# A change to a kernel

A Trainium2 kernel in Tile. Each change is traced through the code before it is run; then its result is given, and at the end why.

## The inputs

From the reference program:

~~~python
D_MODEL = 1024
BATCH = 1
SEQ = 256
DEPTH = 2
EPS = 1e-6
ROPE_THETA = 10000.0
NEG_INF = -1e30
D_FF = 2816
N_BRANCH = 3
MIX_WIDTH = 512
MLA_HEADS = 8
MLA_Q_RANK = 256
MLA_KV_RANK = 128
MLA_NOPE = 64
MLA_ROPE = 32
MLA_V = 64
MLA_QK = MLA_NOPE + MLA_ROPE
ATTN_BLOCK_Q = 128
GDN_HEADS = 4
GDN_DK = 128
GDN_DV = 128
GDN_CONV = 4
GDN_CHUNK = 64
MOBA_HEADS = 8
MOBA_DH = 64
MOBA_BLOCK = 256
MOBA_TOPK = 3
MOBA_QCHUNK = 64
IN_SPLITS = (
    MLA_Q_RANK,
    MLA_KV_RANK,
    MLA_ROPE,
    GDN_HEADS * GDN_DK,
    GDN_HEADS * GDN_DK,
    GDN_HEADS * GDN_DV,
    GDN_HEADS,
    GDN_HEADS,
    GDN_HEADS * GDN_DV,
    3 * MOBA_HEADS * MOBA_DH,
    N_BRANCH * D_MODEL,
)
D_IN = sum(IN_SPLITS)
SC_GROUPS = 8
SC_WIDTH = 512
SC_WIDTH_CONV = 3
CF_GROUPS = 8
CF_WIDTH = 512
CF_WIDTH_CONV = 31
EV_IN = 3 * SC_WIDTH + 2 * CF_WIDTH
EV_OUT_IN = SC_WIDTH + CF_WIDTH
LRU_HEADS = 8
LRU_WIDTH = 512
LRU_BLOCK = LRU_WIDTH // LRU_HEADS
LRU_CONV = 4
LRU_C = 8.0
def setup_inputs(seed=0):
    out = dict(first_inputs(seed))
    for name, value in second_inputs(seed + 1).items():
        if name != "x":
            out[name + "_2"] = value
    return out
def setup_inputs(seed=0):
    import zlib
    import numpy as np
    out = dict(_drawn_inputs(seed))
    spreads = {}
    factors = {'ffa_norm': 2.938,
     'mla_cq_norm': 8.0,
     'mla_ckv_norm': 8.0,
     'mla_q_norm': 8.0,
     'mla_k_norm': 8.0,
     'gdn_out_norm': 4.845,
     'moba_q_norm': 8.0,
     'moba_k_norm': 8.0,
     'ffb_norm': 3.761,
     'ev_cf_conv_b_2': 20.542,
     'ev_cf_ln_g_2': 21.388,
     'ev_cf_ln_b_2': 64.0,
     'od_lru_conv_b_2': 200.0,
     'od_lru_ba_2': 200.0,
     'od_lru_bx_2': 200.0,
     'od_q_norm_g_2': 143.672,
     'od_k_norm_g_2': 154.743,
     'ffn_conv_b_2': 64.0,
     'mix_norm_g_2': 2.86,
     'ffn_norm_g_2': 8.0,
     'od_lru_wa_2': 47.504,
     'od_lru_wx_2': 29.104,
     'od_lru_lam_2': 48.304,
     'od_lru_conv_w_2': 8.0}
    for name, (base, spread) in spreads.items():
        noise = np.random.default_rng([zlib.crc32(name.encode()), seed]).standard_normal(out[name].shape)
        drawn = base * np.exp(spread * noise) if base else spread * noise
        out[name] = jnp.asarray(drawn.astype(out[name].dtype))
    for name, factor in factors.items():
        out[name] = (out[name] * factor).astype(out[name].dtype)
    return out
~~~

## The kernel

This version passes the check below. Parts that the changes do not touch are left out, as marked.

~~~python
from contextlib import ExitStack
import numpy as np
import concourse.bass as bass
import concourse.tile as tile
from concourse import mybir
from concourse._compat import with_exitstack
F32 = mybir.dt.float32
F32R = mybir.dt.float32r
I32 = mybir.dt.int32
AF = mybir.ActivationFunctionType
OP = mybir.AluOpType
AX = mybir.AxisListType.X
S, D, DFF = 256, 1024, 2816
KD, KF = D // 128, DFF // 128
EPS = 1e-6
NEG = -1e30
MAGIC = float(0x5F3759DF)
DILS = ((128, 1), (512, 4), (2048, 16))
# ... lines 19 to 25 stand in the diff
    return [[(c, c + 256)] for c in starts]
_FF_IN = _mixed(*(o + c * 256 for c in range(11) for o in (0, DFF)))
_OUT = _runs((0, D))
def _rows(chunks, *kts):
    cuts = [(sum(kts[:i]), k) for i, k in enumerate(kts)]
    return [(c, cut) for c in chunks for cut in cuts]
STREAMS = {
    "ffa_w_in": _rows(_FF_IN, 8),
    "ffa_w_out": _rows(_OUT, *DOWN_KT),
    "w_in": _rows([[(0, 416), (1952, 1960)]] + [[(c, c + 512)] for c in range(2472, 4008, 512)], 4, 4)
            + _rows(_runs((416, 1952), (1960, 2472), (4008, 7080)), 8),
    "mla_w_uq": _rows([[(0, 768)]], 2),
    "mla_w_ukv": _rows([[(0, 1024)]], 1),
    "w_branch": [([(c, c + 512)], (4 * n, 4)) for n in range(3) for c in (0, 512)],
    "w_out": _rows(_OUT, 8),
    "ffb_w_in": _rows(_FF_IN, 8),
    "ffb_w_out": _rows(_OUT, *DOWN_KT),
    "ev_w_in_2": _rows(_runs((0, 2560)), 8),
    "ev_w_out_2": [(c, (k, 4)) for k in (0, 4) for c in _OUT],
    "od_w_in_2": _rows(_runs((0, 1024)), 8)
                 + [x for c in range(1024, 3328, 768)
                    for x in _rows([[(c, c + 512)]], 4, 4) + _rows(_runs((c + 512, c + 768)), 8)],
    "od_w_out_2": [(c, (k, n)) for k, n in ((0, 4), (4, 2)) for c in _OUT],
    "ffn_w_gate_2": _rows(_runs((0, DFF)), 8),
    "ffn_w_up_2": _rows(_runs((0, DFF)), 8),
    "ffn_w_down_2": _rows(_OUT, *DOWN_KT),
}
W_MOBA, W_GDN, W_Z, W_GATES = 2, 8, 14, 16
def _pack(w, chunks):
    layers, n = w.shape[0], w.shape[-1]
    w = w.reshape(layers, -1, 128, n)
    parts = []
    for l in range(layers):
        for pieces, (k0, kk) in chunks:
            v = np.concatenate([w[l, k0:k0 + kk, :, a:b] for a, b in pieces], axis=2)
            parts.append(v.transpose(1, 0, 2).reshape(-1))
    return np.concatenate(parts)
def _lay_out_params(inp):
    cols = []
    def chan(a):
        a = np.asarray(a).reshape(-1, 128)
        cols.append(a.T)
    def taps(a):
        k, c = a.shape
        cols.append(a.reshape(k, c // 128, 128).transpose(2, 1, 0).reshape(128, -1))
    def row(a):
        cols.append(np.broadcast_to(np.asarray(a).reshape(1, -1), (128, np.asarray(a).size)))
    def pad(a):
        c = np.zeros((128, 1), np.float32)
        c[:a.size, 0] = a
        cols.append(c)
    at = {}
    def put(name, f, a):
        at[name] = sum(c.shape[1] for c in cols)
        f(a)
    put("ffa_norm0", chan, inp["ffa_norm"][0])
    put("first", chan, inp["ffa_norm"][1])
    at["ffa_norm1"] = at["first"]
    for l in range(2):
        for nm in ("mix_norm", "ffb_norm", "mla_cq_norm", "mla_ckv_norm"):
            put(f"{nm}{l}", chan, inp[nm][l])
        for nm in ("mla_q_norm", "mla_k_norm"):
            put(f"{nm}{l}", pad, inp[nm][l])
            put(f"{nm}_rope{l}", row, inp[nm][l][64:96])
        for nm in ("moba_q_norm", "moba_k_norm", "gdn_a_log", "gdn_dt_bias"):
            put(f"{nm}{l}", row, inp[nm][l])
        put(f"gdn_conv{l}", taps, inp["gdn_conv"][l])
# ... lines 93 to 99 left out
    swapped = np.asarray(inp["ev_cf_conv_w_2"][0])[TAPS_HERE:TAPS_PE]
# ... lines 101 to 112 left out
def _constants():
# ... lines 114 to 116 left out
    def put(name, a):
        at[name] = sum(c.shape[1] for c in cols)
        cols.append(np.asarray(a, f).reshape(128, -1))
# ... lines 120 to 143 left out
def _all(gen):
    while True:
        try:
            next(gen)
        except StopIteration as e:
            return e.value
def _mix(main, fill, ratio):
    due = 0.0
    while True:
# ... lines 153 to 157 left out
        while due >= 1:
            due -= 1
            next(fill, None)
def _weave(*gens):
    gens = list(gens)
    while gens:
# ... lines 164 to 170 left out
def _chain(*gens):
    for g in gens:
        for _ in g:
            yield
class _Net:
# ... lines 176 to 180 left out
        ps = bass.MemoryType.PSUM
# ... lines 182 to 197 left out
    def ps(self, name="pm"):
# ... lines 199 to 201 left out
    def chunk(self, name, i, between=None):
        nc = self.nc
        if (name, i) in self.early:
            return self.early.pop((name, i))
        chunks = [(kt, sum(b - a for a, b in cols)) for cols, (_, kt) in STREAMS[name]]
# ... lines 207 to 216 left out
        step = WPIECE // cols
        for k0 in range(0, kt, step):
            kk = min(step, kt - k0)
            m = kk * cols
            if between is not None:
                between(k0)
                nc.sync.dma_start(out=st[:, k0 * cols:k0 * cols + m], in_=src(k0 * cols, m))
            s = st[:, k0 * cols:k0 * cols + m]
            hi = self.whl.tile([128, WPIECE], F32R, tag="whi", name="whi")
            lo = self.whl.tile([128, WPIECE], F32R, tag="wlo", name="wlo")
            self.hi = nc.scalar.activation(hi[:, :m], s, AF.Copy).ins
            nc.vector.tensor_tensor(lo[:, :m], s, hi[:, :m].bitcast(F32), op=OP.subtract)
            v = lambda t: t[:, :m].rearrange("p (k c) -> p k c", k=kk)
            pieces.append((k0, kk, v(hi), v(lo)))
        return pieces
    def lazy(self, name, i):
        nc = self.nc
        chunks = [(kt, sum(b - a for a, b in cols)) for cols, (_, kt) in STREAMS[name]]
        off = sum(128 * kt * cols for kt, cols in chunks[:i])
        kt, cols = chunks[i]
        step = WPIECE // cols
        got = []
        def load():
            got.append(self.wst.tile([128, WMAX], F32, tag="st", name="st"))
            nc.sync.dma_start(out=got[0][:, :kt * cols], in_=bass.AP(
                tensor=self.w[name].tensor, offset=off, ap=[[kt * cols, 128], [1, kt * cols]]))
        def part(k0):
            def high():
                kk = min(step, kt - k0)
                m = kk * cols
                src = got[0][:, k0 * cols:k0 * cols + m]
                hi = self.whl.tile([128, WPIECE], F32R, tag="whi", name="whi")
                lo = self.whl.tile([128, WPIECE], F32R, tag="wlo", name="wlo")
                nc.scalar.activation(hi[:, :m], src, AF.Copy)
                v = lambda t: t[:, :m].rearrange("p (k c) -> p k c", k=kk)
                def low():
                    nc.vector.tensor_tensor(lo[:, :m], src, hi[:, :m].bitcast(F32), op=OP.subtract)
                return (k0, kk, v(hi), v(lo)), low
            return high
        return load, [part(k0) for k0 in range(0, kt, step)]
# ... lines 257 to 261 left out
    def train(self, calls):
        last = None
        for out, a, b, kw in calls:
            if last is None:
                last = self.nc.tensor.matmul(out, a, b, **kw).ins
            else:
                with self.tc.issue_after(last):
                    last = self.nc.tensor.matmul(out, a, b, **kw).ins
    def split(self, hi, lo, src, scale=None):
        nc = self.nc
        if scale is None:
            nc.scalar.activation(hi, src, AF.Copy)
            nc.vector.tensor_tensor(lo, src, hi.bitcast(F32), op=OP.subtract)
        else:
            nc.scalar.activation(hi, src, AF.Copy, scale=scale)
            nc.vector.scalar_tensor_tensor(lo, src, scale, hi.bitcast(F32), op0=OP.mult, op1=OP.subtract)
    def rsqrt(self, v, n, name="rs"):
# ... lines 279 to 284 left out
        for _ in range(3):
# ... lines 286 to 305 left out
    def rows(self, cols, name):
# ... lines 307 to 333 left out
    def stats(self, row=True):
# ... lines 335 to 344 left out
        if row:
            self.R = self.rows(self.rc, "R")
    def xs(self, k):
        return self.xh[:, k, :], self.xl[:, k, :]
    def gather_T(self, p, xs, pieces, first, last, col=0, blocks=2):
        for k0, kk, hi, lo in pieces:
            for b in range(blocks):
                c = slice(col + b * 128, col + (b + 1) * 128)
                for k in range(kk):
                    self.mm3(p[:, b * S:(b + 1) * S], (hi[:, k, c], lo[:, k, c]), xs(k0 + k),
                             first == k0 + k and b == 0, last == k0 + k, skip_group_check=True)
                yield
    def gather_pair(self, ps, xx, pieces, first, last):
        mm = self.nc.tensor.matmul
        for k0, kk, hi, lo in pieces:
            for b, p in enumerate(ps):
                c = slice(b * 128, (b + 1) * 128)
                for k in range(kk):
                    x = xx[:, k0 + k - first]
                    mm(p, hi[:, k, c], x.rearrange("p e s -> p (e s)"), start=first == k0 + k, stop=False,
                       skip_group_check=True)
                    mm(p[:, S:], lo[:, k, c], x[:, 0, :], start=False, stop=last == k0 + k, skip_group_check=True)
    def proj_pair(self, name, i, get, nm):
        ps = [get(nm) for _ in range(2)]
        self.gather_pair(ps, self.xx, self.chunk(name, i), 0, KD - 1)
        return ps
    def gather_nat(self, p, xs, pieces, first, last, cols):
        for k0, kk, hi, lo in pieces:
            for t in range(2):
                for k in range(kk):
                    x = [a[:, t * 128:(t + 1) * 128] for a in xs(k0 + k)]
                    self.mm3(p[:, t * cols:(t + 1) * cols], x, (hi[:, k, :], lo[:, k, :]),
                             first == k0 + k and t == 0, last == k0 + k, skip_group_check=True)
                yield
    def proj_T(self, name, i, nm="pp"):
        p = self.pa(nm)
        yield from self.gather_T(p, self.xs, self.chunk(name, i), 0, KD - 1)
        return p
    def proj_nat(self, name, i, cols, nm="pn"):
        p = self.pa(nm)
        yield from self.gather_nat(p, self.xs, self.chunk(name, i), 0, KD - 1, cols)
        return p
    def wide_nat(self, name, i, cols, nm="pn"):
        ps = [self.pa(nm) for _ in range(2)]
        for j in range(2):
            for k0, kk, hi, lo in self.chunk(name, i + j):
                for t in range(2):
                    for k in range(kk):
                        m = 4 * j + k0 + k
                        x = [a[:, t * 128:(t + 1) * 128] for a in self.xs(m)]
                        self.mm3(ps[t][:, :cols], x, (hi[:, k, :], lo[:, k, :]), m == 0, m == KD - 1)
# ... lines 396 to 399 left out
    def residual(self, gain, name, layer, kts, xs, scale=None):
# ... lines 401 to 403 left out
        for c in range(4):
            pair = not callable(xs) and c < 3
            p = [self.pa("pr") for _ in range(2)] if pair else self.pa("pr")
            k0 = 0
            for j, kk in enumerate(kts):
                pieces = self.chunk(name, (layer * 4 + c) * len(kts) + j)
                if pair:
                    self.gather_pair(p, xs, pieces, -k0, sum(kts) - 1 - k0)
                else:
                    parts = xs if callable(xs) else lambda k: (xs[:, k, 0, :], xs[:, k, 1, :])
                    _all(self.gather_T(p, lambda k: parts(k0 + k), pieces, -k0, sum(kts) - 1 - k0))
                k0 += kk
# ... lines 416 to 439 left out
    def start(self, gain, weights):
# ... lines 441 to 446 left out
        first = self.pat["first"]
        dma(out=self.P[:, :first], in_=self.params[:, :first])
# ... lines 449 to 451 left out
        first_hi = self.hi
        self.early[weights[1]] = self.chunk(*weights[1])
        dma(out=self.C, in_=self.consts[:, :self.cat["dil0"]])
        dma(out=self.P[:, first:], in_=self.params[:, first:])
# ... lines 456 to 461 left out
    def ffn(self, gate, up, down, layer, scale, gain, conv=None):
        nc = self.nc
        v2 = lambda a: a.rearrange("p (b s) -> p b s", b=2)
        with ExitStack() as ctx:
            big = ctx.enter_context(self.tc.tile_pool(name="ffg", bufs=1))
            wk = ctx.enter_context(self.tc.tile_pool(name="ffw", bufs=2))
# ... lines 468 to 476 left out
            for c in range(11):
# ... lines 478 to 480 left out
                else:
                    pg = _all(self.proj_T(*gate(c), "pg"))
                if c == 0:
                    pu = _all(self.proj_T(*up(c), "pu"))
# ... lines 485 to 515 left out
    def attend_p(self, at, T, sc, nsc):
        nc = self.nc
        L = [self.ps("pL") for _ in T]
# ... lines 519 to 523 left out
        for e in range(2):
# ... lines 525 to 540 left out
            prs.append(pr)
        return prs
    def attend_o(self, at, prs, vs, po):
        nc = self.nc
        PT = []
        for pr in prs:
# ... lines 547 to 549 left out
            PT.append(at.tile([128, 384], F32, tag="PT", bufs=2, name="PT"))
# ... lines 551 to 580 left out
    def rope(self, at, x, heads, d, tabs, t):
# ... lines 582 to 584 left out
        m1, m2 = (self.work(at, heads * d).rearrange("p (h d) -> p h d", h=heads) for _ in range(2))
# ... lines 586 to 589 left out
    def rope_tables(self, pool, gain, d, name):
        out = []
        for nm in ("cos", "sin"):
# ... lines 593 to 595 left out
            out.append(t)
        return out
    def mixer(self, l, gain):
        pool = lambda ctx, name, bufs, **kw: ctx.enter_context(
            self.tc.tile_pool(name=name, bufs=bufs, reuse_waits="tile", **kw))
        with ExitStack() as ctx:
# ... lines 602 to 606 left out
            with ExitStack() as c2:
# ... lines 608 to 621 left out
                with ExitStack() as c3:
# ... lines 623 to 630 left out
                    _all(m)
# ... lines 632 to 643 left out
                _all(f2)
            with ExitStack() as c2:
# ... lines 646 to 651 left out
                us = tiles("us")
# ... lines 653 to 660 left out
                with self.tc.manual_schedule(engines={mybir.EngineType.PE}):
                    with ExitStack() as c3:
# ... lines 663 to 665 left out
                        _all(side)
                        _mix(self.gdn_solve(out, us, M), rest, 1.65)
                    cr.close()
                    with ExitStack() as c3:
                        brs[1] = _mix(self.gdn_scan(big, pool(c3, "mxj", 2), scal, out, us, got["sz"], vq), rest, 1.5)
                    _all(rest)
            with ExitStack() as c2:
# ... lines 673 to 675 left out
                _all(self.merge(l, big, mg, 1, got["gate1"], brs[1], (mh, ml)))
                self.residual(gain, "w_out", l, (8,), lambda k: (mh[:, k, :], ml[:, k, :]))
    def gates(self, l, big, out, n, c):
# ... lines 679 to 685 left out
        out.append(th)
    def merge(self, l, big, mg, n, gate, br, last=None):
        nc = self.nc
        for c in range(2):
            pieces = self.chunk("w_branch", 6 * l + 2 * n + c)
            ps = [self.pa("pb") for _ in range(2)]
            for piece in pieces:
                for b in range(2):
                    _all(self.gather_T(ps[b], lambda k: (br[0][:, k, :], br[1][:, k, :]), [piece], 0, 3, col=256 * b))
                    yield
            for b in range(2):
# ... lines 697 to 704 left out
                (nc.gpsimd if last is None else nc.vector).tensor_tensor(v, v, g, op=OP.add)
                if last is not None:
                    self.split(last[0][:, m:m + 2, :], last[1][:, m:m + 2, :], v, 0.5)
    def branch_out(self, big):
        return [big.tile([128, 4, S], F32R, tag=f"br{e}", bufs=2, name=f"br{e}") for e in "hl"]
    def mla_c(self, l, big):
        nc = self.nc
        csb = big.tile([128, 2, 424], F32, name="csb")
        ps = _all(self.wide_nat("w_in", 28 * l, 424, "pc"))
# ... lines 714 to 719 left out
    def mla_qkv(self, l, at, tmp, csb, q, kn, kv):
# ... lines 721 to 731 left out
        for _ in range(3):
# ... lines 733 to 752 left out
        ps = [[self.ps("pq") for h in range(2)] for t in range(2)]
        for k0, kk, hi, lo in self.chunk("mla_w_uq", l):
            for t in range(2):
                for h in range(2):
                    c = slice(h * 384, (h + 1) * 384)
                    self.mm3(ps[t][h][:, :384], cs(k0, t), (hi[:, 0, c], lo[:, 0, c]), k0 == 0, k0 == 1)
# ... lines 759 to 860 left out
    def gdn_gates(self, l, gp, csb):
# ... lines 862 to 876 left out
        for _ in range(2):
# ... lines 878 to 930 left out
    def gdn_keys(self, gk, at, raw, Dn, beta):
# ... lines 932 to 935 left out
        for t in range(2):
            p = self.transposes("pgk", lambda h: raw[:, h, t * 128:(t + 1) * 128])
            kr.append(gk.tile([128, 512], F32, name=f"kr{t}"))
# ... lines 939 to 950 left out
        for t in range(2):
            p = self.ps("pA")
            self.inner(p, raw, raw, t)
            A.append(gk.tile([128, 256], F32, name=f"A{t}"))
# ... lines 955 to 972 left out
    def gdn_rest(self, out, wk, raw, scal, Dt, kr, rs, vq):
# ... lines 974 to 998 left out
        for t in range(2):
# ... lines 1000 to 1002 left out
            qd.append(wk.tile([128, 512], F32, name=f"qd{t}"))
# ... lines 1004 to 1066 left out
    def gdn_solve(self, out, us, M):
# ... lines 1068 to 1070 left out
        for t in range(2):
            pw = [self.ps("pw") for _ in range(2)]
# ... lines 1073 to 1084 left out
            nc.scalar.activation(us[t], p, AF.Copy)
            yield
    def gdn_scan(self, big, wk, scal, out, us, sz, vq):
# ... lines 1088 to 1113 left out
        for c in range(4):
# ... lines 1115 to 1119 left out
            if c > 0:
# ... lines 1121 to 1124 left out
                nc.vector.tensor_tensor(vn[wr, :], us[t][wr, :], po[wr, :], op=OP.subtract)
                yield
            else:
                vn = us[t]
# ... lines 1129 to 1141 left out
                cc = slice(h * 128, (h + 1) * 128)
                mm(po[orow, cc], qkT[t][wr, h * 64:h * 64 + 64], vn[wr, cc],
                   start=(c == 0 and h == 0), stop=True, skip_group_check=True)
            nc.scalar.activation(on[orow, :], po[orow, :], AF.Copy)
            yield
            if c == 1:
                ons = [norm(0, on)]
            if c == 2:
                yield
                finish(0, ons[0])
        r = norm(1, on)
        for _ in range(4):
            yield
        finish(1, r)
        yield
        return oh, ol
    def gdn_z(self, l, big, wk):
        nc = self.nc
        sz = big.tile([128, 4, S], F32, name="sz")
        g = self.par(f"gdn_out_norm{l}", 1)
        for c in range(2):
            p = yield from self.proj_T("w_in", 28 * l + W_Z + c, "pz")
            v = sz[:, 2 * c:2 * c + 2, :]
            nc.vector.tensor_tensor(v, p.rearrange("p (b s) -> p b s", b=2), self.Rb(), op=OP.mult)
            th = wk.tile([128, 2, S], F32, tag="gth", name="zt")
            nc.scalar.activation(th, v, AF.Tanh, scale=0.5)
            nc.vector.scalar_tensor_tensor(v, th, 1.0, v, op0=OP.add, op1=OP.mult)
            nc.vector.tensor_scalar(v, v, g, 0.5, op0=OP.mult, op1=OP.mult)
        return sz
    def diagonals(self, pool):
        nc = self.nc
        n, here, there = 4 * TAPS, TAPS_HERE, TAPS_PE - TAPS_HERE
        self.cw = pool.tile([128, n], F32, name="cw")
        nc.scalar.activation(self.cw, self.par("cf_conv", n), AF.Copy, scale=0.5)
        cs = pool.tile([128, 4 * there], F32, name="cws")
        nc.scalar.activation(cs, self.par("cf_swap", 4 * there), AF.Copy, scale=0.5)
        eye = pool.tile([128, 64], F32, name="eye2")
        half = lambda c: slice(64 * c, 64 * c + 64)
        for c in range(2):
            nc.gpsimd.tensor_copy(eye[half(c), :], self.ident[half(c), half(c)])
        self.dg = pool.tile([128, 4, TAPS_PE, 64], F32, name="dg")
        for b in range(4):
            for k0, m, w in ((0, here, self.cw[:, TAPS * b:TAPS * b + here]), (here, there, cs[:, there * b:there * (b + 1)])):
                nc.gpsimd.tensor_tensor(self.dg[:, b, k0:k0 + m, :], eye.unsqueeze(1).to_broadcast([128, m, 64]),
                                        w.unsqueeze(2).to_broadcast([128, m, 64]), op=OP.mult)
    def even(self, gain):
        nc = self.nc
        v2 = lambda a: a.rearrange("p (b s) -> p b s", b=2)
        half = lambda c: slice(64 * c, 64 * c + 64)
        ET = mybir.EngineType
        with ExitStack() as ctx:
            big = ctx.enter_context(self.tc.tile_pool(name="evb", bufs=1))
            wk = ctx.enter_context(self.tc.tile_pool(name="evw", bufs=2))
            ctx.enter_context(self.tc.manual_schedule(engines={ET.PE, ET.DVE, ET.Activation}))
            yh = big.tile([128, 8, S], F32R, name="yh")
            yl = big.tile([128, 8, S], F32R, name="yl")
            ys = lambda k: (yh[:, k, :], yl[:, k, :])
            u, us = (big.tile([128, 4, S + TAPS - 1], F32, name=n) for n in ("u", "us"))
            nc.gpsimd.memset(u[:, :, 0:TAPS - 1], 0.0)
            cv = big.tile([128, 4, S], F32, name="cv")
            sq = big.tile([128, 4, S], F32, name="sq")
            RR = big.tile([128, S], F32, name="RR")
            hn = big.tile([128, 8], F32, name="hn")
            CW = lambda b, k: self.cw[:, TAPS * b + k:TAPS * b + k + 1]
            T2 = lambda n: wk.tile([128, 2, S], F32, tag=n, name=n)
            tt, stt = nc.vector.tensor_tensor, nc.vector.scalar_tensor_tensor
# ... lines 1208 to 1213 stand in the diff
                    cost, part = todo.pop(0)
                    spent[0] -= cost
                    part()
                if not todo:
                    spent[0] = 0.0
            names = [("ev_w_in_2", i) for i in (6, 8, 7, 9, 2, 4, 0, 3, 5, 1)] + [("ev_w_out_2", i) for i in range(8)]
            stream = []
            for name, i in names:
                load, parts = self.lazy(name, i)
                stream += [(load if k == 0 else None, part) for k, part in enumerate(parts)]
            ready = []
            at = [0]
            def high():
                if at[0] < len(stream):
                    load, part = stream[at[0]]
                    at[0] += 1
                    if load:
                        load()
                    piece, low = part()
                    ready.append(piece)
                    return low
                return lambda: None
            def step(p, xs, first, last, us=1.6):
                _all(self.gather_T(p, xs, [ready.pop(0)], first, last))
                low = high()
                pump(us)
                low()
            def proj(nm):
                p = got[nm] = self.pa("p" + nm[0])
                return [lambda: step(p, self.xs, 0, KD - 1)] * 2
            def row():
                self.R = self.rows(self.rc, "R")
            def gate(c):
                def z():
                    got["z"] = T2("z")
                    tt(got["z"], v2(got[f"g{c}"]), self.Rb(), op=OP.mult)
                    nc.scalar.activation(got["z"], got["z"], AF.Tanh, scale=0.5)
                def a():
                    got["ua"] = T2("ua")
                    tt(got["ua"], v2(got[f"a{c}"]), self.Rb(), op=OP.mult)
                def out():
                    b = slice(2 * c, 2 * c + 2)
                    stt(u[:, b, TAPS - 1:], got["z"], 1.0, got["ua"], op0=OP.add, op1=OP.mult)
                    for e in range(2):
                        nc.scalar.dma_start(out=us[half(e), b, :], in_=u[half(1 - e), b, :])
                    for m in (2 * c, 2 * c + 1):
                        nc.scalar.activation(cv[:, m, :], u[:, m, TAPS - 1:], AF.Identity, scale=CW(m, TAPS - 1),
                                             bias=self.par("cf_b", 1, m))
                return (0.6, z), (0.6, a), (0.6, out)
            def taps(c):
                def tap(m, k):
                    return lambda: stt(cv[:, m, :], u[:, m, k:k + S], CW(m, k), cv[:, m, :], op0=OP.mult, op1=OP.add)
                return [(0.4, tap(m, k)) for k in range(TAPS_PE, TAPS - 1) for m in (2 * c, 2 * c + 1)]
            def train(b):
                if b % 2 == 0:
                    got["pcv", b] = [self.ps("pcv") for _ in range(2)]
                ps, e = got["pcv", b - b % 2], b % 2
                for i in range(TAPS_HERE):
                    for x, k in ((0, i), (1, TAPS_HERE + i)):
                        for r in range(2):
# ... lines 1274 to 1280 stand in the diff
                return [(0.6, one(r)) for r in range(2)]
            def scaled(c):
                def part():
                    got["t1"] = T2("t1")
                    tt(got["t1"], v2(got[f"c{c}"]), self.Rb(R=RR), op=OP.mult)
                return 0.6, part
            def short(c):
                def cx():
                    got["cx"] = wk.tile([128, 2, S + 2], F32, tag="cx", name="cx")
                    nc.gpsimd.memset(got["cx"][:, :, 0:2], 0.0)
                    tt(got["cx"][:, :, 2:], v2(got[f"x{c}"]), got["t1"], op=OP.mult)
                    got["cs"] = T2("cs")
                    for b in range(2):
                        nc.scalar.activation(got["cs"][:, b, :], got["cx"][:, b, 2:], AF.Copy,
                                             scale=self.par("sc_conv", 1, 3 * (2 * c + b) + 2))
                def tap(b, k):
                    def part():
                        o = got["cs"][:, b, :]
                        stt(o, got["cx"][:, b, k:k + S], self.par("sc_conv", 1, 3 * (2 * c + b) + k), o, op0=OP.mult, op1=OP.add)
                        if (b, k) == (1, 0):
                            nc.gpsimd.tensor_tensor(got["cs"], got["cs"], self.Rb(), op=OP.mult)
                    return part
                return [(0.6, cx)] + [(0.4, tap(b, k)) for k in (1, 0) for b in range(2)]
            def gated(c):
                def y():
                    got["y"] = T2("y")
                    tt(got["y"], v2(got[f"b{c}"]), got["cs"], op=OP.mult)
                    nc.scalar.activation(yh[:, 2 * c:2 * c + 2, :], got["y"], AF.Copy)
                def low():
                    tt(yl[:, 2 * c:2 * c + 2, :], got["y"], yh[:, 2 * c:2 * c + 2, :].bitcast(F32), op=OP.subtract)
                return (0.6, y), (0.6, low)
            def mean():
                pm = self.ps("pmean")
                for k in range(4):
                    nc.tensor.matmul(pm[:, :S], self.ones, cv[:, k, :], start=(k == 0), stop=(k == 3))
                def less():
                    m = wk.tile([128, S], F32, tag="mean", name="mean")
# ... lines 1318 to 1324 stand in the diff
                    for k in range(4):
                        nc.tensor.matmul(p[:, t:t + 1], sq[:, k, t * 128:(t + 1) * 128], self.ones[:, 0:1],
                                         start=(k == 0), stop=(k == 3))
                def root():
# ... lines 1329 to 1335 stand in the diff
                    nc.tensor.matmul(p[:, t * 128:(t + 1) * 128], got["r"][:, t:t + 1].to_broadcast([128, 128]),
                                     self.ident, start=True, stop=True)
                def copy():
                    got["RL"] = self.nrm.tile([128, S], F32, tag="R", bufs=2, name="RL")
                    nc.vector.tensor_copy(got["RL"], p[:, :S])
                def norm(b):
                    def part():
                        vv = cv[:, b:b + 2, :]
                        tt(vv, vv, self.Rb(R=got["RL"]), op=OP.mult)
                        th = got["th", b] = T2("th")
                        for e in range(2):
                            nc.scalar.activation(th[:, e, :], cv[:, b + e, :], AF.Tanh, scale=hn[:, b + e:b + e + 1],
                                                 bias=hn[:, 4 + b + e:5 + b + e])
                        for m in (b, b + 1):
                            nc.vector.tensor_scalar(cv[:, m, :], cv[:, m, :], self.par("ln_g", 1, m),
                                                    self.par("ln_b", 1, m), op0=OP.mult, op1=OP.add)
                    return part
                def out(b):
                    def part():
                        th = got["th", b]
                        stt(th, th, 1.0, cv[:, b:b + 2, :], op0=OP.add, op1=OP.mult)
                        nc.scalar.activation(yh[:, 4 + b:6 + b, :], th, AF.Copy, scale=0.5)
                        stt(yl[:, 4 + b:6 + b, :], th, 0.5, yh[:, 4 + b:6 + b, :].bitcast(F32), op0=OP.mult, op1=OP.subtract)
                    return part
                add((0.4, copy), (1.4, norm(0)), (1.4, norm(2)), (1.4, out(0)), (1.4, out(2)))
            lows = [high() for _ in range(2)]
            for low in lows:
                low()
            nc.vector.tensor_scalar(hn, self.par("ln_g", 8), 0.5, None, op0=OP.mult)
            a0, a1 = proj("a0")
            a0()
            self.stats(row=False)
            a1()
            row()
            g0, g1 = proj("g0")
            g0()
            add(gate(0)[1], (0.4, lambda: tt(RR, self.R, self.R, op=OP.mult)))
            g1()
            add(gate(0)[0], gate(0)[2])
            a0, a1 = proj("a1")
            a0()
            add(*taps(0))
            a1()
            g0, g1 = proj("g1")
            g0()
            train(0)
            todo.insert(0, gate(1)[1])
            g1()
            todo.insert(0, gate(1)[0])
            train(1)
            todo.insert(0, gate(1)[2])
            c0, c1 = proj("c0")
            c0()
            add(*join(0), *taps(1))
            c1()
            todo.insert(0, scaled(0))
            x0, x1 = proj("x0")
            x0()
            x1()
            todo[:0] = short(0)
            train(2)
            b0, b1 = proj("b0")
            b0()
            b1()
            todo[:0] = gated(0)
            train(3)
            add(*join(1))
# ... lines 1403 to 1428 stand in the diff
                    self.update(gain, c - 1, ps[c - 1])
            self.update(gain, 3, ps[3])
    def odd(self, gain):
        nc = self.nc
        v2 = lambda a: a.rearrange("p (b s) -> p b s", b=2)
        with ExitStack() as ctx:
            big = ctx.enter_context(self.tc.tile_pool(name="odb", bufs=1))
            wk = ctx.enter_context(self.tc.tile_pool(name="odw", bufs=2))
            yh = big.tile([128, 6, S], F32R, name="yh")
            yl = big.tile([128, 6, S], F32R, name="yl")
            wa, wx = (big.tile([128, 4, 128], F32, name=nm) for nm in ("wa", "wx"))
            for w, src in ((wa, self.lru[0]), (wx, self.lru[1])):
                nc.gpsimd.memset(w, 0.0)
                for e in range(2):
                    nc.scalar.dma_start(out=w[64 * e:64 * e + 64, :, 64 * e:64 * e + 64],
                                        in_=src[0, e::2].rearrange("h i j -> i h j"))
            dil = big.tile([128, 1152], F32, name="dil")
            nc.scalar.dma_start(out=dil, in_=self.consts[:, self.cat["dil0"]:])
            xc = big.tile([128, 4, S], F32, name="xc")
            hs = big.tile([128, 4, S], F32, name="lh")
            qT, kT, q, k, v = (big.tile([128, 3, 2, S], F32, name=nm) for nm in ("qT", "kT", "q", "k", "v"))
            gqk = big.tile([128, 1], F32, name="gqk")
            nc.vector.scalar_tensor_tensor(gqk, self.par("od_q_norm_g_2", 1), 0.125, self.par("od_k_norm_g_2", 1),
                                           op0=OP.mult, op1=OP.mult)
            ys = lambda k: (yh[:, k, :], yl[:, k, :])
            def lru_x():
                ps = []
                for c in range(2):
                    ps.append((yield from self.proj_T("od_w_in_2", c, "plx")))
                self.stats()
                return ps
            def lru_conv(c, p):
                z = wk.tile([128, 2, S + 3], F32, tag="lz", name="lz")
                nc.gpsimd.memset(z[:, :, 0:3], 0.0)
                nc.vector.tensor_tensor(z[:, :, 3:], v2(p), self.Rb(), op=OP.mult)
                W = lambda m, k: self.par("lru_conv", 1, 4 * m + k)
                for b in range(2):
                    m = 2 * c + b
                    nc.scalar.activation(xc[:, m, :], z[:, b, 3:], AF.Identity, scale=W(m, 3),
                                         bias=self.par("lru_conv_b", 1, m))
                for k in (2, 1, 0):
                    for b in range(2):
                        m = 2 * c + b
                        nc.vector.scalar_tensor_tensor(xc[:, m, :], z[:, b, k:k + S], W(m, k), xc[:, m, :],
                                                       op0=OP.mult, op1=OP.add)
                yield
            def qkv(i, z):
                ss = self.tiny.tile([128, 24], F32, tag="ss24", bufs=2, name="ssd")
                for g in range(3):
                    if g == 0:
                        ps = yield from self.wide_nat("od_w_in_2", 4 + 3 * i, 512, "pd")
                        for t in range(2):
                            nc.scalar.activation(z[:, 0:2, t, :], v2(ps[t]), AF.Copy, scale=self.rc[:, t:t + 1])
                    elif g == 2:
                        p = yield from self.proj_nat("od_w_in_2", 6 + 3 * i, 256, "pd")
                        self.nat_heads(z[:, g], p, 256)
                    if i == 2:
                        continue
                    junk = wk.tile([128, 512], F32, tag="junk", name="junk")
                    nc.scalar.activation(junk, z[:, g].rearrange("p t c -> p (t c)"), AF.Square)
                    nc.vector.reduce_sum(ss[:, 8 * g:8 * g + 8], junk.rearrange("p (a d) -> p a d", d=64), axis=AX)
                if i == 2:
                    return
                nc.vector.tensor_scalar(ss, ss, 1.0 / 64, EPS, op0=OP.mult, op1=OP.add)
                r = self.rsqrt(ss, 24, "rd")
                for g in range(3):
                    zz = z[:, g].rearrange("p t (h d) -> p (t h) d", h=4)
# ... lines 1496 to 1523 left out
            def lru_out():
                for c in range(2):
                    ps.append(self.pa("pr"))
                    yield from self.gather_T(ps[c], ys, self.chunk("od_w_out_2", c), 0, 5)
            px = _all(lru_x())
# ... lines 1529 to 1532 left out
            _all(turned)
            _all(core)
            turned = turn(1, k, kT)
            _mix(lru_gate(), turned, 0.5)
            _all(turned)
# ... lines 1538 to 1540 left out
            _all(fill)
            self.norm_begin(gain)
            for c in range(4):
                if c > 1:
                    ps.append(self.pa("pr"))
                    _all(self.gather_T(ps[c], ys, self.chunk("od_w_out_2", c), 0, 5))
                _all(self.gather_T(ps[c], lambda k: ys(4 + k), self.chunk("od_w_out_2", 4 + c), -4, 1))
                self.update(gain, c, ps[c])
    def dil_attn(self, wk, dil, qT, kT, v, yh, yl, PTs, values):
        nc = self.nc
        spans = (slice(0, 384), slice(384, 1152))
        rows = [slice(64 * e, 64 * e + 64) for e in range(2)]
        def first(j, out):
            T = lambda nm: self.tiny.tile([128, 4], F32, tag=f"d{nm}", name=f"d{nm}")
            pr = [wk.tile([128, 1152], F32, tag="dpr", bufs=4, name="dpr") for _ in range(2)]
            mx, sm = [T("mx") for _ in range(2)], [T("sm") for _ in range(2)]
            for i, (gs, t, n) in enumerate((((0, 1, 2), 0, 128), ((0, 1), 1, 256), ((2,), 1, 256))):
                L = [self.ps(f"pdL{i}") for _ in range(2)]
                self.train([(L[e][:, a * n:(a + 1) * n], qT[rows[e], g, j, t * 128:(t + 1) * 128],
                             kT[rows[e], g, j, 0:n], dict(start=True, stop=True))
# ... lines 1561 to 1576 left out
            out.append(pr)
        prs = []
        yield from first(0, prs)
        for j in range(2):
            if j == 0:
                yield from first(1, prs)
            PT = {}
# ... lines 1584 to 1591 left out
            _all(values)
            po = self.ps("pdo")
            self.train([(po[rows[e], q], v[:, g, t, (2 * j + e) * 64:(2 * j + e + 1) * 64], PT[g, e][:, c],
# ... lines 1595 to 1703 left out
~~~

## The check

Each version is built for the chip and then run in the instruction-level simulator with its race detector on. The run must end, and the outputs must be finite and agree with the reference within bounds. A version can fail by a data race, a semaphore race, a deadlock, NaN or inf, wrong values, a read of memory that it has not written, or a refusal by the build. The simulator fills memory that was never written with NaN and refuses most reads of bytes that still belong to an earlier tile. Tile gives a tile its slot at its first write; tiles of one tag take their slots in the order in which the code first writes them, while other ready work may be reordered; a deadlock over slots is found when the kernel is built. The race detector takes semaphore waits and drains, with what follows from them, as order. Queue order serves between TensorE's matmuls and transposes, except in the row-tile case below; on another engine it does not order a compute instruction's write after an earlier compute instruction's read, whatever the distance. It also counts as data races, when nothing orders them, two engines on one PSUM bank and 32-partition quadrant, reads included; two matmuls from different row tiles of one tiling mode into one bank and quadrant; and two Pool instructions in which different Q7 cores both read or both write the same 16 partitions, the cores being counted from each operand's start partition. A wait on an engine's compute instruction covers its earlier compute instructions. Most reads of SBUF or PSUM bytes last written under another tensor's name are refused, padding included.

## Change 1, to the kernel above

~~~diff
--- before.py
+++ after.py
@@ -19,7 +19,7 @@
 DOWN_KT = (8, 7, 7)
 WMAX = 2048
 WPIECE = 1024
-TAPS, TAPS_HERE, TAPS_PE = 31, 10, 20
+TAPS, TAPS_HERE, TAPS_PE = 31, 9, 18
 def _runs(*spans):
     return [[(c, c + 256)] for a, b in spans for c in range(a, b, 256)]
 def _mixed(*starts):
@@ -1208,6 +1208,9 @@
             todo, got, spent = [], {}, [0.0]
             def add(*parts):
                 todo.extend(parts)
+            def drain():
+                while todo:
+                    pump(todo[0][0])
             def pump(us):
                 spent[0] += us
                 while todo and spent[0] >= 0.5 * todo[0][0]:
@@ -1274,7 +1277,7 @@
                             nc.tensor.matmul(ps[r][half(r ^ x), e * S:(e + 1) * S], self.dg[half(r), b, k, :],
                                              (us if x else u)[half(r), b, k:k + S], start=(i == 0),
                                              stop=(i == TAPS_HERE - 1), skip_group_check=True)
-                pump(4.0)
+                pump(3.6)
             def join(c):
                 def one(r):
                     return lambda: tt(cv[:, 2 * c:2 * c + 2, :], cv[:, 2 * c:2 * c + 2, :], v2(got["pcv", 2 * c][r]), op=OP.add)
@@ -1318,7 +1321,7 @@
                     nc.scalar.activation(m, pm[:, :S], AF.Copy, scale=1.0 / 512)
                     tt(cv, cv, m.unsqueeze(1).to_broadcast([128, 4, S]), op=OP.subtract)
                     nc.scalar.activation(sq, cv, AF.Square)
-                add((1.2, less))
+                todo.insert(0, (1.2, less))
             def var():
                 p = self.ps("pvar")
                 for t in range(2):
@@ -1329,7 +1332,7 @@
                     v = self.tiny.tile([128, 2], F32, tag="vms", name="vln")
                     nc.vector.tensor_scalar(v, p[:, 0:2], 1.0 / 512, EPS, op0=OP.mult, op1=OP.add)
                     got["r"] = self.rsqrt(v, 2, "rln")
-                add((2.4, root))
+                todo.insert(0, (2.4, root))
             def scale_rows():
                 p = self.ps("prow")
                 for t in range(2):
@@ -1403,26 +1406,25 @@
             c0, c1 = proj("c1")
             c0()
             c1()
-            todo.insert(0, scaled(1))
+            todo.append(scaled(1))
+            drain()
+            mean()
             x0, x1 = proj("x1")
             x0()
+            var()
             x1()
-            add(*short(1))
+            todo[:0] = short(1)
             b0, b1 = proj("b1")
             b0()
-            mean()
+            scale_rows()
             b1()
             todo[:0] = gated(1)
-            pump(2.0)
-            var()
             self.norm_begin(gain)
             ps = []
             for c in range(4):
                 ps.append(self.pa("pr"))
                 step(ps[c], ys, 0, 7)
-                if c == 1:
-                    scale_rows()
-            pump(9.0)
+            drain()
             for c in range(4):
                 step(ps[c], lambda k: ys(4 + k), -4, 3, 0.0)
                 if c > 0:
~~~

### Trace

1. Hunks in order.
- Constants: `TAPS_HERE` 10 to 9 and `TAPS_PE` 20 to 18. Touches tiles `cws` and `dg`, the `cf_swap` columns, the `train` and `taps` loops.
- `drain()`: a new host loop over `todo` and `pump`.
- `train`: `pump(4.0)` becomes `pump(3.6)`.
- `mean` and `var`: `less` and `root` go to the front of `todo`.
- Tail: `scaled(1)` is appended and drained. `mean()` moves before x1, `var()` between its halves, `scale_rows()` between b1's halves. `short(1)` goes to the front. `pump(2.0)` goes, `pump(9.0)` becomes `drain()`. Touches `cv`, `sq`, `yh`, `yl` and the banks pmean, pvar, prow, pr.

2. Are all 31 taps still covered once? `train` runs i = 0..8 with k = i and k = 9 + i, so 0..17. `taps` has `range(TAPS_PE, TAPS - 1)` = 18..29, and `out` gives 30 through `CW(m, TAPS - 1)`. In `diagonals`, here = 9 and there = 9; `dg` is [128, 4, 18, 64], filled at 0..8 from `cw` and 9..17 from `cs`. The host slice `[TAPS_HERE:TAPS_PE]` gives 9 rows, matching `4 * there` columns. The line that puts `cf_swap` is left out. Coverage holds on what is printed, and the tiles shrink.

3. Do the shorter trains upset PSUM? `start=(i == 0)` and `stop=(i == TAPS_HERE - 1)` follow the constant. Bank `ps[r]` takes only rows `half(r)`, so one row tile per bank. For x = 0 and 1 the outputs are `half(r ^ x)`, different quadrants. At odd b the start clears bits only, not the data of columns 0..255, as the Trainium skill's PSUM page states; the even train is complete by then. Sound.

4. Can `drain` loop for ever? Each call adds `todo[0][0]` > 0 to `spent[0]`, and a part runs once it reaches half its cost. A negative balance is repaid in a few passes. No printed part adds to `todo` without end, so it terminates.

5. The queue by hand, as parts are traced only when popped. After g0's second half `todo` is empty; a1's first half runs z and out of `gate(0)`, so u blocks 0, 1 exist. `taps(0)` adds 24 parts of 0.4. a1's second half runs 4 (20 left), g1's first 4 (16), `train(0)` with 3.6 runs 9 (7). `gate(1)[1]` goes in front; g1's second half runs it and two or three taps. `train(1)` runs z and all remaining taps, and the queue empties. `gate(1)[2]` runs in c0's first half, so u blocks 2, 3 are written before `train(2)`.

6. Middle: `join(0)` and 24 `taps(1)` are added. c0's second half runs both joins and one tap (23). x0's halves run `scaled(0)` and about 6 or 7 taps. `train(2)` runs all five parts of `short(0)` and some taps; b0's halves run 8 more, leaving about 5. `gated(0)` goes in front and `train(3)` runs both its parts and the rest. Thus yh blocks 0, 1 are written. c1's first half runs `join(1)`. The shift from 4.0 to 3.6 leaves every producer before its consumer.

7. Does `mean()` read a finished cv? After c1 the queue holds only `scaled(1)`; `drain()` runs it, setting `got["t1"]`. All taps and joins are traced by then. `less` is queued at cost 1.2; x1's first half pumps 1.6 and runs it, so `sq` is written before `var()` reads it. `root` costs 2.4; the second half pumps 1.6, above 1.2, so `got["r"]` exists. These close on `spent[0] >= 0.5 * todo[0][0]`.

8. `short(1)`, five parts, goes in front. b1's first half pumps 1.6: cx (1.0 left), then taps to about 0.2; one or two taps remain. `scale_rows()` reads `got["r"]`, present, and appends copy, norm(0), norm(2), out(0), out(2). b1's second half finishes the short taps, leaving 1.0, runs copy, leaving 0.6; norm(0) needs 0.7 and stays. `got["cs"]` is complete. Good so far.

9. Who writes yh blocks 2, 3 before the first output step? `todo[:0] = gated(1)` only queues y and low. The removed `pump(2.0)` was the call that ran them: costs 0.6 and 0.6. Now the next line is `self.norm_begin(gain)`, a method that is not passed the local `todo`; its body is left out. Then c = 0: `step(ps[c], ys, 0, 7)`.

10. Inside `step` the first statement is `_all(self.gather_T(p, xs, [ready.pop(0)], first, last))`; `pump(us)` comes after. Ready pieces: ten projections took two each, 20 in all, so this pop gives `ev_w_out_2` chunk 0, rows (0, 4), 256 columns, one piece with k0 = 0 and kk = 4. It calls `ys(k)` for k = 0..3. Blocks 0, 1 come from `gated(0)`. Blocks 2, 3 of `yh` and `yl` are named as outputs only by `yh[:, 2 * c:2 * c + 2, :]` with c = 1, in `gated(1)`, still in the queue; `out(0)` and `out(2)` write 4..7.

11. Could scheduling rescue it? Tile takes dependences from tracing order: the matmul is traced before the writes, so the edge is a write after a read. PE, DVE and Activation are also under `manual_schedule`. The matmuls on k = 2, 3 must read before y and low write. Those bytes are unwritten or last written under an earlier pool's tile.

12. The remaining places. After c = 0, the pump (0.6 + 1.6 = 2.2) runs y, low and norm(0), so c = 1..3 read written blocks. The final `drain()` runs out(0), out(2) before the `ys(4 + k)` steps. PSUM slot counts are left out, so the new pmean, pvar, prow order cannot be summed.

13. Weighing: one certain fault, on every schedule: output step c = 0 reads blocks 2, 3 of `yh` and `yl` before their only writer. Non-finite or wrong values would follow only if that read were let through. The forecast is a refused read of memory without this tile's data.

Verdict before the run: it reads memory that it has not written, or goes out of bounds (chance of passing: 3 in 100).

### Result

The version read memory that it had not written, or went out of bounds.

~~~text
RuntimeError: Attempt to read data for sbuf tensor yh_15058 (id: 1931) accessed memory that's potentially conflicting with
  - gx_13244 (line 469, 
~~~

## Trying a fix

Step 9 found this fault, and steps 10 and 11 confirm it: the message's `yh_15058` is the tile `yh`, read without its own data. `gx_13244 (line 469,` is the earlier tile that the message names; the rest is cut. A repair must trace `gated(1)` before `step(ps[c], ys, 0, 7)`.

~~~diff
--- before.py
+++ after.py
@@ -1420,4 +1420,5 @@
             b1()
             todo[:0] = gated(1)
+            pump(2.0)
             self.norm_begin(gain)
             ps = []
~~~

The balance before the call is about 0.6, so `pump(2.0)` gives 2.6: y and low run, then norm(0), leaving about 0. Both halves of blocks 2 and 3 are thus traced before the first output step. The short taps are finished by then, so `got["cs"]` is complete. The remaining risk is the moved pmean, pvar and prow tiles, whose slot counts stand in left-out lines; their few live tiles make a pass likely. Chance of passing: 81 in 100.

The patched version passed the check.

The pass confirms that tracing y and low before the first output step ends the refused read; the patched version was not run on a chip. The patch cures the fault, and the matmuls now depend on the writes. It gives up one line of the change, the removal of `pump(2.0)`, and traces norm(0) ahead of `norm_begin`. The forecast's view of the PSUM slots was a guess at left-out lines. No run tested another hunk alone.

## Why change 1 failed

The rule that decides is tracing order, set by the code: a writer still queued in `todo` when its reader is traced comes after that read. The stated check then refuses bytes that still belong to an earlier tile. Before the change, `pump(2.0)` protected these lines.

A chip would be harmed (not run): the code places the write after the read, so the first output chunk would be summed from stale bytes.

The trace in hindsight. The forecast was right. Steps 9 to 11 decided it.

Step 12 is false in "The final `drain()` runs out(0), out(2)". In the failing version the balance after c = 0 is 2.2 - 0.6 - 0.6 - 1.4 = -0.4. Then c = 1 reaches 1.2 and runs norm(2), c = 2 reaches 1.4 and runs out(0), and c = 3 reaches 1.6 and runs out(2). `drain()` finds the queue empty.

The result settles step 11's doubt: the bytes belonged to an earlier tile. Steps 2, 9 and 12 noted left-out lines (`cf_swap`, `norm_begin`, PSUM slots); the verdict did not need them. The trace named no second fault, and the patched version's pass showed none.

To carry over. When a change removes or moves a pump or a consumer in a kernel that queues its writers as closures, check for each consumer that the queued writers of the bytes it reads are run before it is traced, and whether its helper pumps before or after its own reads.
